# A change to a kernel

A Trainium2 kernel in raw Bass for eight cores. Each change is traced through the code before it is run; then its result is given, and at the end why.

## The inputs

From the reference program:

~~~python
D_MODEL = 1024
BATCH = 8
SEQ = 2048
DEPTH = 1
D_MIX = D_MODEL
FOX_HEADS = 8
FOX_HEAD_DIM = 64
FOX_WIDTH = FOX_HEADS * FOX_HEAD_DIM
MLSTM_HEADS = 4
MLSTM_HEAD_DIM = 128
MLSTM_WIDTH = MLSTM_HEADS * MLSTM_HEAD_DIM
MLSTM_CONV = 4
MLSTM_CHUNK = 64
Q_BLOCK = 128
IN_COLS = 3 * FOX_WIDTH + FOX_HEADS + 3 * MLSTM_WIDTH + 2 * MLSTM_HEADS + MLSTM_WIDTH
D_FF = 2816
FFN_CONV = 3
N_MOD = 6
EPS = 1e-6
def setup_inputs(seed: int = 0) -> dict:
    key = jax.random.key(seed)
    ks = jax.random.split(key, 24)
    f32 = jnp.float32
    nrm = lambda k, shape: jax.random.normal(k, shape, f32)
    x = nrm(ks[0], (BATCH, SEQ, D_MODEL))
    c = nrm(ks[1], (BATCH, D_MODEL))
    w_ada = nrm(ks[2], (DEPTH, D_MODEL, N_MOD * D_MODEL)) * (0.5 * D_MODEL ** -0.5)
    b_ada = 0.02 * nrm(ks[3], (DEPTH, N_MOD * D_MODEL))
    g_pre_mix = 1.0 + 0.05 * nrm(ks[4], (DEPTH, D_MODEL))
    g_post_mix = 1.0 + 0.05 * nrm(ks[5], (DEPTH, D_MODEL))
    w_in = nrm(ks[6], (DEPTH, D_MODEL, IN_COLS)) * D_MODEL ** -0.5
    b_gate = jnp.concatenate([
        3.0 + 0.5 * nrm(ks[7], (DEPTH, FOX_HEADS)),
        0.1 * nrm(ks[8], (DEPTH, MLSTM_HEADS)),
        3.0 + 0.5 * nrm(ks[9], (DEPTH, MLSTM_HEADS))],
        axis=-1)
    mlstm_conv_w = nrm(ks[10], (DEPTH, MLSTM_CONV, 2 * MLSTM_WIDTH)) * MLSTM_CONV ** -0.5
    mlstm_conv_b = 0.02 * nrm(ks[11], (DEPTH, 2 * MLSTM_WIDTH))
    g_mlstm_head = 1.0 + 0.05 * nrm(ks[12], (DEPTH, MLSTM_WIDTH))
    w_out = nrm(ks[13], (DEPTH, D_MIX, D_MODEL)) * D_MIX ** -0.5
    g_pre_ffn = 1.0 + 0.05 * nrm(ks[14], (DEPTH, D_MODEL))
    g_post_ffn = 1.0 + 0.05 * nrm(ks[15], (DEPTH, D_MODEL))
    w_up = nrm(ks[16], (DEPTH, D_MODEL, 2 * D_FF)) * D_MODEL ** -0.5
    ffn_conv_w = nrm(ks[17], (DEPTH, FFN_CONV, 2 * D_FF)) * FFN_CONV ** -0.5
    ffn_conv_b = 0.02 * nrm(ks[18], (DEPTH, 2 * D_FF))
    w_down = nrm(ks[19], (DEPTH, D_FF, D_MODEL)) * D_FF ** -0.5
    return {"x": x, "c": c, "w_ada": w_ada, "b_ada": b_ada, "g_pre_mix": g_pre_mix,
            "g_post_mix": g_post_mix, "w_in": w_in, "b_gate": b_gate, "mlstm_conv_w": mlstm_conv_w,
            "mlstm_conv_b": mlstm_conv_b, "g_mlstm_head": g_mlstm_head, "w_out": w_out,
            "g_pre_ffn": g_pre_ffn, "g_post_ffn": g_post_ffn, "w_up": w_up, "ffn_conv_w": ffn_conv_w,
            "ffn_conv_b": ffn_conv_b, "w_down": w_down}
~~~

## The kernel

This version passes the check below. Parts that the changes do not touch are left out, as marked.

~~~python
import math
from contextlib import ExitStack
import numpy as np
import concourse.bass as bass
import concourse.mybir as mybir
from concourse.bass_utils import run_bass_kernel_spmd
F32 = mybir.dt.float32
BF16 = mybir.dt.bfloat16
AF = mybir.ActivationFunctionType
ALU = mybir.AluOpType
NCORES = 8
SEQ = 2048
DM = 1024
# ... lines 14 to 19 stand in the diff
C_GOM = 64
C_GPF = 72
C_GOF = 80
C_MCW = 88
C_MCB = 120
C_GMH = 128
C_FCW = 132
C_FCB = 264
C_BG = 308
NSM = 324
def build_nc(debug_taps=False):
    nc = bass.Bass("TRN2", target_bir_lowering=False)
# ... lines 32 to 40 left out
    d_wada = nc.dram_tensor("wada", [48 * 128, 1024], F32, kind="ExternalInput").ap()
    d_smalls = nc.dram_tensor("smalls", [128, NSM], F32, kind="ExternalInput").ap()
    d_consts = nc.dram_tensor("consts", [128, 512], F32, kind="ExternalInput").ap()
    d_out = nc.dram_tensor("out", [SEQ, DM], F32, kind="ExternalOutput").ap()
    d_bc = nc.dram_tensor("bcs", [4, 1024], F32)
    d_x1 = nc.dram_tensor("x1s", [SEQ, DM], F32).ap()
    pe, act, dve, pool, sp = nc.tensor, nc.scalar, nc.vector, nc.gpsimd, nc.sync
    def xblk(d, blk):
        return d.rearrange("(c p) t -> p c t", p=128)[:, :, blk * 512:(blk + 1) * 512]
    with ExitStack() as st:
        def sem(name):
            return st.enter_context(nc.semaphore(name))
        def sbt(stack, name, F, dt):
            return stack.enter_context(nc.sbuf_tensor("sb_" + name, [128, F], dt))
        def AP(t, F, off, dims, p0=0, npart=128):
            return bass.AP(t, p0 * F + off, [[F, npart]] + [list(d) for d in dims])
        PSALL = st.enter_context(nc.psum_tensor("ps", [128, 4096], F32))
        PS = [PSALL[:, i * 512:(i + 1) * 512] for i in range(8)]
        smalls = sbt(st, "smalls", NSM, F32)
        cf = sbt(st, "cf", 512, F32)
# ... lines 61 to 63 left out
        cs_bf = sbt(st, "cs_bf", 8, BF16)
        modT = sbt(st, "modT", 48, F32)
        der = sbt(st, "der", 32, F32)
# ... lines 67 to 69 left out
        BCE = sbt(st, "BCE", 1024, F32)
        ident_f = cf[:, 0:128]
        tri_f = cf[:, 128:256]
        ones_f = cf[:, 256:384]
        ident_b = cb[:, 0:128]
        ones_b = cb[:, 256:384]
        trineg_b = cb[:, 384:512]
        s_stage = sem("stage_ended")
        s_const = sem("pool_constants")
        s_small = sem("dma_smalls")
        s_cf = sem("dma_cf")
# ... lines 81 to 86 stand in the diff
        s_der2 = sem("dve_der2")
        stages = [0]
        def end_stage():
            stages[0] += 1
            for e in (pe, act, dve, pool, sp):
                e.drain().then_inc(s_stage, 1)
                e.wait_ge(s_stage, 5 * stages[0])
        def hblk(c, blk):
            return BIGA[:, c * 2048 + blk * 512: c * 2048 + (blk + 1) * 512]
# ... lines 96 to 110 stand in the diff
            j = MODJ[s]
            dve.wait_ge(s_modps, s + 1)
            dve.tensor_tensor(modT[:, j:j + 1], PS[bank][:, 0:1],
                              smalls[:, C_BADA + j:C_BADA + j + 1], ALU.add).then_inc(s_mod, 1)
        with ExitStack() as phB:
            OT = sbt(phB, "OT", 8 * 2048, BF16)
            CS = sbt(phB, "CS", 256, F32)
            AI = sbt(phB, "AI", 64, F32)
            FW = sbt(phB, "FW", 12416, BF16)
            OTF = OT[:].bitcast(F32)
            XB = [OTF[:, i * 4096:(i + 1) * 4096] for i in range(2)]
            WTM = FW[:, 0:8192]
            WM = [FW[:, 8192 + i * 1024: 8192 + (i + 1) * 1024] for i in range(4)]
# ... lines 124 to 129 stand in the diff
                ch = 8 + n % 8
                pool.dma_start(out=WM[n % 4], in_=d_wfm[ch * 128:(ch + 1) * 128, :]).then_inc(s_wm[n % 4], 16)
            with ExitStack() as ph:
                WA = [sbt(ph, f"wa{i}", 1024, BF16) for i in range(4)]
                GT = sbt(ph, "GT", 256, F32)
# ... lines 135 to 145 stand in the diff
                s_ln = sem("act_lnA")
                s_rstd = sem("act_rstdA")
                s_xn = sem("dve_xnA")
# ... lines 149 to 162 stand in the diff
                s_gcum = sem("pe_gate_sums")
                s_s = sem("pe_scores")
                s_exp = sem("act_p")
# ... lines 166 to 218 stand in the diff
                        i = pe.matmul(PS[4 + blk % 2], onesD[:, :], SQ[:, kc * 512:(kc + 1) * 512],
                                      start=(kc == 0), stop=(kc == 7))
                    i.then_inc(s_ssum, 1)
                def pe_bank(n):
# ... lines 223 to 231 stand in the diff
                def pe_proj(blk, s):
                    bank = pe_bank(12 * blk + s)
                    if s < 8:
                        ch = s // 2 + (4 if s % 2 == 0 else 0)
                        if blk == 0:
                            pe.wait_ge(s_w[ch], 16)
                        for kc in range(8):
                            if s == 0:
                                pe.wait_ge(s_h, 8 * blk + kc + 1)
                            i = pe.matmul(bank, W[ch][:, kc * 128:(kc + 1) * 128], hblk(kc, blk),
                                          start=(kc == 0), stop=(kc == 7))
                        i.then_inc(s_kps if s % 2 == 0 else s_qps, 1)
                    else:
                        tt = blk * 4 + s - 8
                        if tt == 0:
                            pe.wait_ge(s_wtv, 16)
                        for kc in range(8):
                            i = pe.matmul(bank, BIGA[:, kc * 2048 + tt * 128: kc * 2048 + (tt + 1) * 128],
                                          WTV[:, kc * 528: kc * 528 + 512], start=(kc == 0), stop=(kc == 7))
                        i.then_inc(s_vps, 1)
                def pe_gates(blk):
                    if blk == 0:
                        pe.wait_ge(s_mod, 16)
                    for tt in range(blk * 4, blk * 4 + 4):
                        for kc in range(8):
                            i = pe.matmul(PS[6][:, tt * 16:(tt + 1) * 16],
                                          BIGA[:, kc * 2048 + tt * 128: kc * 2048 + (tt + 1) * 128],
                                          WTV[:, kc * 528 + 512: kc * 528 + 528], start=(kc == 0), stop=(kc == 7))
                    i.then_inc(s_gps, 1)
                def pe_f():
# ... lines 262 to 268 stand in the diff
                        if blk == 3:
                            pe.wait_ge(s_h, 8 * (blk + 1))
# ... lines 271 to 277 stand in the diff
                                pe.wait_ge(s_ga, 2)
# ... lines 279 to 324 stand in the diff
                        act.wait_ge(s_ssum, blk)
                    act.activation(SQ[:, 0:4096], XB[blk % 2], AF.Square).then_inc(s_sq, 1)
                def act_rstd(blk):
                    act.wait_ge(s_ssum, blk + 1)
                    if blk:
                        act.wait_ge(s_xn, 8 * blk)
                    act.activation(RSTD[:, 0:512], PS[4 + blk % 2], AF.Ln, bias=kcol[:, 0:1]).then_inc(s_ln, 1)
                    act.wait_ge(s_ln, blk + 1)
                    act.activation(RSTD[:, 0:512], RSTD[:, 0:512], AF.Exp, scale=-0.5).then_inc(s_rstd, 1)
                def act_q(blk, ch):
                    bank = PS[(12 * blk + 2 * ch + 1) % 4]
                    act.wait_ge(s_qps, 4 * blk + ch + 1)
                    for hh in range(2):
                        hq = 2 * ch + hh
                        act.activation(QZ[hh * 64:(hh + 1) * 64, hq * 2048 + blk * 512: hq * 2048 + (blk + 1) * 512],
                                       bank[hh * 64:(hh + 1) * 64, :], AF.Identity, scale=0.125).then_inc(s_qz, 1)
                def act_f():
                    act.wait_ge(s_small, 16)
                    act.activation(cs_bf[:], smalls[:, C_C:C_C + 8], AF.Silu).then_inc(s_cs, 1)
# ... lines 344 to 375 stand in the diff
                    dve.tensor_tensor(xs, xs, RSTD[:, 0:512], ALU.mult).then_inc(s_xn, 1)
                def dve_h(blk, c):
                    dve.wait_ge(s_xn, blk * 8 + c + 1)
                    dve.tensor_scalar(hblk(c, blk), XB[blk % 2][:, c * 512:(c + 1) * 512], der[:, c:c + 1], modT[:, c:c + 1],
                                      ALU.mult, ALU.add).then_inc(s_h, 1)
                def dve_norm(blk, c):
                    if c < 8:
                        dve_xn(blk, c)
                    if c >= 1:
# ... lines 385 to 396 stand in the diff
                    dve.wait_ge(s_g, 1)
                    dve.tensor_tensor(AP(GX, 256, 0, [[16, 16], [1, 16]]), AP(GT, 256, 0, [[16, 16], [1, 16]]),
                                      AP(smalls, NSM, C_BG, [[0, 16], [1, 16]]), ALU.add).then_inc(s_g, 1)
                    dve.memset(OFFS[:, 0:16], 0.0).then_inc(s_g, 1)
                def dve_gates2():
                    dve.wait_ge(s_gcum, 1)
                    for j in range(16):
                        dve.wait_ge(s_g, 3 + j)
# ... lines 405 to 439 stand in the diff
                        dve_h(0, c)
                    for blk in range(4):
                        if blk == 3:
# ... lines 443 to 486 stand in the diff
                act_f()
                dve_f()
                end_stage()
            WOR = sbt(phB, "WOR", 8192, BF16)
            WO = WOR
# ... lines 492 to 498 stand in the diff
                ACM = [WORF[:, i * 1024:(i + 1) * 1024] for i in range(3)]
                SIG = [WORF[:, 3072 + i * 512: 3584 + i * 512] for i in range(2)]
# ... lines 501 to 514 left out
                RWP = [sbt(ph, f"RWP{i}", 100, F32) for i in range(2)]
# ... lines 516 to 544 left out
                s_pv = sem("pe_pv")
# ... lines 546 to 573 left out
                def pool_m():
# ... lines 575 to 579 left out
                    for i in range(3):
                        pool.memset(AP(V[i], 516, 128, [[129, 4], [1, 1]]), 1.0).then_inc(s_cinit, 1)
                    for half in range(2):
                        for i in range(8):
# ... lines 584 to 590 left out
                            pool.tensor_scalar(sg, sg, 0.5, 0.5, ALU.mult, ALU.add).then_inc(s_sg, 1)
# ... lines 592 to 594 left out
                            pool.tensor_tensor(GP[:, i * 512:(i + 1) * 512], sg, GMB[:], ALU.mult).then_inc(s_gp, 1)
# ... lines 596 to 616 left out
                def pool_cd(c):
                    if c:
                        pool.wait_ge(s_ct, c)
                    pool.tensor_tensor(h129(CD[:]), h129(CT[:]), bc4(GE, 256, DECAY + (c + 1) * 4, 129),
                                       ALU.mult).then_inc(s_cd, 1)
                def pool_vw(c):
# ... lines 623 to 625 left out
                    pool.tensor_tensor(h129(VW[c % 2][:]), h129(V[c % 3][:]), bc4(GE, 256, WGN + c * 4, 129),
                                       ALU.mult).then_inc(s_vw, 1)
                def pool_wk(c):
                    if c >= 2:
                        pool.wait_ge(s_p, c - 1)
                    pool.tensor_tensor(h4(WK[c % 2][:]), AP(cf, 512, 128, [[0, 4], [1, 128]]), bc4(GE, 256, WG + c * 4, 128),
# ... lines 632 to 641 stand in the diff
                    half, p = n // 8, n % 2
                    pe.wait_ge(s_wm[n % 4], 16 * (n // 4 + 1))
# ... lines 644 to 651 left out
                    for b2 in range(2):
                        for kc in range(8):
                            i = pe.matmul(PS[2 * p + b2], WM[n % 4][:, kc * 128:(kc + 1) * 128], hblk(kc, 2 * half + b2),
                                          start=(kc == 0), stop=(kc == 7))
                    i.then_inc(s_mps, 1)
                def pe_o(t):
# ... lines 658 to 663 left out
                    for kc in range(8):
                        i = pe.matmul(PS[4 + t % 2], BIGA[:, kc * 2048 + t * 128: kc * 2048 + (t + 1) * 128],
                                      WTM[:, kc * 1024 + 512: (kc + 1) * 1024], start=(kc == 0), stop=(kc == 7))
                    i.then_inc(s_mops, 1)
                def pe_v(t):
                    if t:
                        pe.wait_ge(s_mv, t)
                    for kc in range(8):
                        i = pe.matmul(PS[0], BIGA[:, kc * 2048 + t * 128: kc * 2048 + (t + 1) * 128],
                                      WTM[:, kc * 1024: kc * 1024 + 512], start=(kc == 0), stop=(kc == 7))
                    i.then_inc(s_mvp, 1)
                def pe_yt(c):
# ... lines 676 to 678 left out
                    for h in range(4):
                        i = pe.matmul(PS[3].bitcast(BF16)[:, h * 128:(h + 1) * 128], Y[c % 2][:, h * 128:(h + 1) * 128], ident_b,
                                      is_transpose=True)
                    i.then_inc(s_ytp, 1)
                def pe_m():
                    for half in range(2):
                        c0 = half * 8
                        for i8 in range(8):
# ... lines 687 to 691 left out
                            if half == 0 and i8 == 0:
                                pe.matmul(PS[7][0:64, 0:128], AI[:, 0:64], ident_f, is_transpose=True).then_inc(s_gcp, 1)
# ... lines 694 to 710 left out
                        for c in range(c0, c0 + 8):
# ... lines 712 to 721 left out
                            for h in range(4):
# ... lines 723 to 727 left out
                                i = pe.matmul(DEN[:, h:h + 1], q_h, c_h[:, 128:129], start=False, stop=True,
                                              skip_group_check=True)
                            i.then_inc(s_pv, 1)
                            if c < 15:
                                pe.wait_ge(s_kt, c + 1)
                                pe.wait_ge(s_vw, c + 1)
                                for h in range(4):
                                    i = pe.matmul(dcol(h), KT[c % 2][:, h * 128:(h + 1) * 128],
                                                  VW[c % 2][:, h * 129:(h + 1) * 129], start=True, stop=True,
                                                  skip_group_check=True)
# ... lines 738 to 755 left out
                def pe_kt(c):
                    if c:
                        pe.wait_ge(s_kt, c)
                    for h in range(4):
                        i = pe.matmul(PS[2].bitcast(BF16)[:, h * 128:(h + 1) * 128],
                                      QKm[:, (4 + h) * 2048 + c * 128: (4 + h) * 2048 + (c + 1) * 128], ident_b,
                                      is_transpose=True)
                    i.then_inc(s_ktp, 1)
                def act_conv(n):
                    p, ch = n % 2, n % 8
                    act.wait_ge(s_mps, n + 1)
# ... lines 767 to 770 left out
                    act.activation(ACM[n % 3], PSALL[:, 1024 * p: 1024 * (p + 1)], AF.Identity,
                                   bias=smalls[:, C_MCB + ch: C_MCB + ch + 1],
                                   scale=smalls[:, C_MCW + ch * 4 + 3: C_MCW + ch * 4 + 4]).then_inc(s_macc, 1)
                def act_silu(n):
                    half, ch = n // 8, n % 8
# ... lines 776 to 778 left out
                def act_tanh(t):
# ... lines 780 to 782 left out
                    act.activation(SIG[t % 2], PS[4 + t % 2], AF.Tanh, scale=0.5).then_inc(s_sig, 1)
                def act_v(c):
# ... lines 785 to 787 left out
                    act.activation(AP(V[c % 3], 516, 0, [[129, 4], [1, 128]]), h4(PS[0]), AF.Copy).then_inc(s_mv, 1)
                def act_cb(c):
                    act.wait_ge(s_ct, c + 1)
                    act.activation(CB[c % 2][:], CT[:], AF.Copy).then_inc(s_cb2, 1)
                def act_sq(c):
# ... lines 793 to 795 left out
                    act.activation(SQ4[c % 2][:], PS[4 + c % 2], AF.Square, scale=128.0 ** -0.5).then_inc(s_sqm, 1)
                def act_r(c):
# ... lines 798 to 800 left out
                    act.activation(RR[:, c * 4:(c + 1) * 4], RR[:, c * 4:(c + 1) * 4], AF.Exp, scale=-0.5).then_inc(s_rr, 1)
                def act_ot(c):
                    act.wait_ge(s_ytp, c + 1)
                    act.activation(AP(OT, 16384, 4 * 2048 + c * 128, [[2048, 4], [1, 128]]),
                                   h4(PS[3].bitcast(BF16)[:, 0:512]), AF.Copy).then_inc(s_ot, 1)
# ... lines 806 to 848 left out
                def dve_taps(n):
                    half, p, ch = n // 8, n % 2, n % 8
# ... lines 851 to 866 left out
                def dve_g_b():
# ... lines 868 to 870 left out
                    for k in range(4):
                        src, dst, sh = RWP[k % 2], RWP[(k + 1) % 2], 4 * 2 ** k
# ... lines 873 to 962 left out
            def pool_wu(w):
                ch = up_chunk(w)
# ... lines 965 to 967 left out
            with ExitStack() as ph:
# ... lines 969 to 1014 left out
                def pe_htrans(t):
# ... lines 1016 to 1021 left out
                    for c in range(8):
                        ii = pe.matmul(PS[6 + t % 2].bitcast(BF16)[:, c * 128:(c + 1) * 128], HB[t % 3][:, c * 128:(c + 1) * 128],
                                       ident_b, is_transpose=True)
# ... lines 1025 to 1092 left out
        with ExitStack() as ph:
# ... lines 1094 to 1096 left out
            with ExitStack() as ph2:
# ... lines 1098 to 1133 left out
                def act_acc(w, hf):
                    ch, o = up_chunk(w), 2048 * (w % 2)
# ... lines 1136 to 1138 left out
                    act.activation(ACC[w % 3][:, hf * 1024:(hf + 1) * 1024], PSALL[:, o + hf * 1024: o + (hf + 1) * 1024],
                                   AF.Identity, bias=smalls[:, C_FCB + ch: C_FCB + ch + 1],
                                   scale=smalls[:, C_FCW + ch * 3 + 2: C_FCW + ch * 3 + 3]).then_inc(s_acc, 1)
# ... lines 1142 to 1243 left out
    K, N = w.shape
# ... lines 1245 to 1301 left out
~~~

## The check

Each version is built for the chip and then run in the instruction-level simulator with its race detector on. The run must end, and the outputs must be finite and agree with the reference within bounds. A version can fail by a data race, a semaphore race, a deadlock, NaN or inf, wrong values, a read of memory that it has not written, or a refusal by the build. The simulator fills memory that was never written with NaN and refuses most reads of bytes that still belong to an earlier tile.

## Change 1, to the kernel above

~~~diff
--- before.py
+++ after.py
@@ -14,6 +14,8 @@
 DFF = 2816
 EPS = 1e-6
 NEG = -30000.0
+NVA = 64 + 16 * 512 + 64
+BF16_ONE_PAIR = 1.0 + 0x3F80 / 2.0 ** 23
 C_C = 0
 C_BADA = 8
 C_GPM = 56
@@ -81,6 +83,7 @@
         s_cb = sem("dma_cb")
         s_cs = sem("act_silu_c")
         s_wa = [sem(f"dma_wa{i}") for i in range(4)]
+        s_wb = [sem(f"dma_wb{i}") for i in range(16)]
         s_modps = sem("pe_mod")
         s_mod = sem("dve_mod")
         s_der = sem("dve_der")
@@ -96,15 +99,21 @@
         MODJ = list(range(8, 16)) + list(range(8)) + list(range(16, 48))
         def pool_mod(s):
             j = MODJ[s]
-            if s >= 4:
+            if s >= 20:
                 pool.wait_ge(s_modps, s - 3)
             pool.dma_start(out=WA[s % 4][:], in_=d_wada[j * 128:(j + 1) * 128, :]).then_inc(s_wa[s % 4], 16)
         def pe_mod(s, bank):
-            pe.wait_ge(s_wa[s % 4], 16 * (s // 4 + 1))
-            if s >= 2:
+            if s < 16:
+                pe.wait_ge(s_wb[s], 16)
+                wt = WB[s]
+            else:
+                pe.wait_ge(s_wa[s % 4], 16 * (s // 4 - 3))
+                wt = WA[s % 4][:]
+            if 2 <= s < 16:
                 pe.wait_ge(s_mod, s - 1)
+            col = max(0, s - 16)
             for kc in range(8):
-                i = pe.matmul(PS[bank][:, 0:1], WA[s % 4][:, kc * 128:(kc + 1) * 128], cs_bf[:, kc:kc + 1],
+                i = pe.matmul(PS[bank][:, col:col + 1], wt[:, kc * 128:(kc + 1) * 128], cs_bf[:, kc:kc + 1],
                               start=(kc == 0), stop=(kc == 7))
             i.then_inc(s_modps, 1)
         def dve_mod(s, bank):
@@ -124,6 +133,7 @@
             s_wtm = sem("dma_wtm")
             s_wm = [sem(f"dma_wm{i}") for i in range(4)]
             s_mps = sem("pe_mproj")
+            s_bcw = sem("dma_bc_out")
             def pool_wm(n):
                 if n >= 4:
                     pool.wait_ge(s_mps, n - 3)
@@ -135,11 +145,12 @@
                 GX = sbt(ph, "GX", 256, F32)
                 SPc = sbt(ph, "SPc", 256, F32)
                 OFFS = sbt(ph, "OFFS", 17 * 16, F32)
-                MID = sbt(ph, "MID", 128, F32)
-                BIASF = sbt(ph, "BIASF", 1024, F32)
-                QK = sbt(ph, "QKf", 4 * 2048, BF16)
+                R1 = sbt(ph, "R1", 128, F32)
+                SPL = sbt(ph, "SPL", 384, BF16)
+                KZ = sbt(ph, "KZ", 8 * 2048, BF16)
                 QZ = AR
-                VA = sbt(ph, "VA", 16 * 1024, BF16)
+                VA = sbt(ph, "VA", NVA, BF16)
+                WB = [KZ[:, i * 1024:(i + 1) * 1024] for i in range(16)]
                 s_xb = [sem(f"dma_xb{i}") for i in range(2)]
                 s_sq = sem("act_sqA")
                 s_ssum = sem("pe_ssumA")
@@ -149,14 +160,17 @@
                 s_h = sem("dve_hA")
                 s_wtv = sem("dma_wtv")
                 s_w = [sem(f"dma_wq{i}") for i in range(8)]
-                s_zero = sem("dve_qz_va_init")
+                s_zero = sem("dve_qz_zero")
+                s_kz = sem("pool_kz_fixed_rows")
+                s_rowps = sem("pe_cs_rows")
+                s_rows = sem("act_cs_rows")
+                s_aug = sem("dma_cs_rows")
                 s_qps = sem("pe_q")
                 s_kps = sem("pe_k")
                 s_qz = sem("act_qz")
                 s_k = sem("dve_k")
                 s_vps = sem("pe_v")
                 s_va = sem("act_va")
-                s_vd = sem("dve_va")
                 s_gps = sem("pe_gates")
                 s_g = sem("dve_gate_steps")
                 s_ga = sem("act_gate_steps")
@@ -166,53 +180,99 @@
                 s_o = sem("pe_o")
                 s_rd = sem("dve_recip")
                 s_on = sem("dve_o")
-                LA = 3
-                items = [(h, qb, j) for h in range(8) for qb in range(8) for j in range(2 * qb + 2)]
-                G_CS, G_END = 21, 39
-                def mod_due(idx):
-                    return idx % 17 == 5 and idx // 17 < 32
+                G_CS, G_END = 20, 24
+                groups, blocks = [], []
+                for h in range(8):
+                    for qb in range(4):
+                        b = len(blocks)
+                        blocks.append((h, qb))
+                        for j in range(0, 4 * qb, 2):
+                            groups.append((h, b, [(j, 0, 512, 0), (j + 1, 512, 512, 0)]))
+                        groups.append((h, b, [(4 * qb, 0, 512, 0), (4 * qb + 1, 512, 384, 128)]))
+                        groups.append((h, b, [(4 * qb + 2, 0, 256, 256), (4 * qb + 3, 256, 128, 384)]))
+                def mod_due(g):
+                    return g % 3 == 1 and g // 3 < 32
+                def scores(g):
+                    return PSALL[:, (g % 2) * 1024:(g % 2) * 1024 + 1024]
+                def width(g):
+                    return sum(t[2] for t in groups[g][2])
+                def v_ones(h, j):
+                    o = 64 + j * 512 + h * 64
+                    if h % 2 == 0:
+                        return AP(VA, NVA, o, [[NVA - 64 - o, 2], [1, 64]])
+                    return AP(VA, NVA, 0, [[o, 2], [1, 64]])
+                ROWPS = PSALL[:, 2048:3072].bitcast(BF16)
                 with ExitStack() as phW:
                     SQ = sbt(phW, "sqA", 4096, BF16)
                     RSTD = BCE
                     WTV = FW[:, 8192:12416]
                     W = [FW[:, i * 1024:(i + 1) * 1024] for i in range(8)]
-                PT = [sbt(ph, f"ptf{i}", 256, BF16) for i in range(4)]
-                RD = [sbt(ph, f"rdf{i}", 256, F32) for i in range(2)]
+                PT = [sbt(ph, f"ptf{i}", 1024, BF16) for i in range(3)]
+                RD = [sbt(ph, f"rdf{i}", 512, F32) for i in range(2)]
+                ROWS = sbt(ph, "csrows", 2048, BF16)
+                KZF = KZ[:].bitcast(F32)
+                QZF = QZ[:].bitcast(F32)
+                def heads4(t, p0, n, parity):
+                    return t[p0:p0 + n, :].rearrange("p (c l) -> p c l", l=2048)[:, :, parity * 1024:(parity + 1) * 1024]
+                def pool_fixed_rows():
+                    n = 0
+                    for parity in range(2):
+                        pa = 64 - parity * 64
+                        for t, p0, cnt, v in ((KZF, pa, 64, 0.0), (KZF, pa, 3, BF16_ONE_PAIR), (QZF, pa + 32, 3, BF16_ONE_PAIR)):
+                            if n:
+                                pool.wait_ge(s_kz, n)
+                            pool.memset(heads4(t, p0, cnt, parity), v).then_inc(s_kz, 1)
+                            n += 1
                 def pool_f():
                     pool.memset(kcol[:, 0:1], EPS).then_inc(s_const, 1)
                     pool.memset(kcol[:, 1:2], -0.5 * math.log(128.0)).then_inc(s_const, 1)
                     pool.memset(kcol[:, 2:3], 1.0).then_inc(s_const, 1)
-                    for s in range(4):
-                        pool_mod(s)
+                    for s in range(16):
+                        pool.dma_start(out=WB[s], in_=d_wada[MODJ[s] * 128:(MODJ[s] + 1) * 128, :]).then_inc(s_wb[s], 16)
                     pool.memset(onesD[:], 2.0 ** -10).then_inc(s_const, 1)
                     pool.memset(onesH[:], 2.0 ** -7).then_inc(s_const, 1)
-                    for s in range(4, 16):
-                        pool_mod(s)
                     for n, ch in enumerate((4, 0, 5, 1, 6, 2, 7, 3)):
-                        if n == 2:
-                            pool.wait_ge(s_xb[1], 16)
                         pool.dma_start(out=W[ch], in_=d_wfm[ch * 128:(ch + 1) * 128, :]).then_inc(s_w[ch], 16)
                     pool.dma_start(out=WTV, in_=d_wtv).then_inc(s_wtv, 16)
                     pool.dma_start(out=cb[:], in_=d_consts).then_inc(s_cb, 16)
+                    pool.wait_ge(s_modps, 16)
+                    pool.wait_ge(s_zero, 10)
+                    pool_fixed_rows()
+                    pool.wait_ge(s_va, 4)
+                    for s in range(16, 20):
+                        pool_mod(s)
                     pool.wait_ge(s_qps, 16)
                     pool.wait_ge(s_kps, 16)
                     pool.wait_ge(s_vps, 16)
                     pool.wait_ge(s_gps, 4)
                     for n in range(4):
                         pool_wm(n)
+                    for s in range(20, 48):
+                        pool_mod(s)
                     pool.dma_start(out=WTM, in_=d_wtm).then_inc(s_wtm, 16)
-                    for s in range(16, 48):
-                        pool_mod(s)
                 def sp_f():
                     sp.dma_start(out=smalls[:], in_=d_smalls).then_inc(s_small, 16)
                     for blk in range(4):
                         if blk == 1:
-                            sp.dma_start(out=cf[:], in_=d_consts).then_inc(s_cf, 16)
-                            sp.wait_ge(s_modps, 12)
+                            sp.wait_ge(s_w[0], 16)
                         if blk >= 2:
                             sp.wait_ge(s_h, 8 * (blk - 1))
                         sp.dma_start(out=XB[blk % 2].rearrange("p (c t) -> p c t", c=8),
                                      in_=xblk(d_xT, blk)).then_inc(s_xb[blk % 2], 16)
+                    sp.dma_start(out=cf[:], in_=d_consts).then_inc(s_cf, 16)
+                    sp.wait_ge(s_kz, 6)
+                    sp.wait_ge(s_qz, 32)
+                    for h in range(8):
+                        pa = 64 - (h % 2) * 64
+                        if h == 0:
+                            sp.wait_ge(s_rows, 2)
+                        sp.dma_start(out=QZ[pa:pa + 3, h * 2048:(h + 1) * 2048], in_=ROWS[3 * h:3 * h + 3, :]).then_inc(s_aug, 16)
+                        sp.dma_start(out=KZ[pa + 32:pa + 35, h * 2048:(h + 1) * 2048],
+                                     in_=ROWS[32 + 3 * h:35 + 3 * h, :]).then_inc(s_aug, 16)
+                    sp.wait_ge(s_der2, 4)
+                    for v, (src, c0) in enumerate([(der, 8), (der, 16), (modT, 24), (der, 24)]):
+                        sp.dma_start(out=bass.AP(d_bc, v * 1024, [[1, 128], [128, 8]]), in_=src[:, c0:c0 + 8],
+                                     allow_slow_non_contiguous=True).then_inc(s_bcw, 16)
                 def pe_ssum(blk):
                     pe.wait_ge(s_sq, blk + 1)
                     for kc in range(8):
@@ -223,9 +283,9 @@
                     if n >= 4:
                         blk, s = (n - 4) // 12, (n - 4) % 12
                         if s >= 8:
-                            pe.wait_ge(s_vd, 4 * blk + s - 7)
+                            pe.wait_ge(s_va, 4 * blk + s - 7)
                         elif s % 2 == 0:
-                            pe.wait_ge(s_k, 4 * blk + s // 2 + 1)
+                            pe.wait_ge(s_k, 2 * (4 * blk + s // 2 + 1))
                         else:
                             pe.wait_ge(s_qz, 2 * (4 * blk + s // 2 + 1))
                     return PS[n % 4]
@@ -262,7 +322,7 @@
                     pe.wait_ge(s_cs, 1)
                     for s in range(16):
                         pe_mod(s, 6 + (s % 2))
-                        if s == 9:
+                        if s == 7:
                             pe.wait_ge(s_const, 5)
                             pe_ssum(0)
                     for blk in range(4):
@@ -271,7 +331,7 @@
                             pe_gates(3)
                         for s in range(12):
                             pe_proj(blk, s)
-                            if blk < 3 and s == 2:
+                            if blk < 3 and s == (7 if blk == 0 else 2):
                                 pe_ssum(blk + 1)
                             if blk == 3 and s == 2:
                                 pe.wait_ge(s_cf, 16)
@@ -279,46 +339,55 @@
                                 pe.wait_ge(s_g, 1)
                                 pe.matmul(PS[6][:, 0:256], tri_f, SPc[:, 0:256], start=True, stop=True)
                                 pe.matmul(PS[7][:, 0:256], ones_f, SPc[:, 0:256], start=True, stop=True).then_inc(s_gcum, 1)
+                            if blk == 3 and s == 7:
+                                pe_rows()
                         if blk < 3:
                             pe_gates(blk)
-                    pe.wait_ge(s_k, 16)
+                    pe.wait_ge(s_k, 32)
                     pe.wait_ge(s_qz, 32)
                     pe.wait_ge(s_va, 16)
-                    pe.wait_ge(s_vd, 16)
+                    pe.wait_ge(s_aug, 256)
+                    for g in range(2):
+                        pe_scores(g)
+                    for g in range(len(groups)):
+                        if g + 2 < len(groups):
+                            pe_scores(g + 2)
+                        pe_pv(g)
+                        if mod_due(g):
+                            pe_mod(16 + g // 3, 7)
+                def pe_rows():
                     pe.wait_ge(s_cb, 16)
-                    for idx in range(len(items) + LA):
-                        if idx < len(items):
-                            h, qb, j = items[idx]
-                            last = (j == 2 * qb + 1)
-                            diag = (j >= 2 * qb)
-                            q0 = qb * 256 + (128 if last else 0)
-                            nq = 128 if last else 256
-                            if idx >= 4:
-                                pe.wait_ge(s_exp, idx - 3)
-                            i = pe.matmul(PS[idx % 4][:, 0:nq],
-                                          QK[:, (h // 2) * 2048 + j * 128: (h // 2) * 2048 + (j + 1) * 128],
-                                          QZ[:, h * 2048 + q0: h * 2048 + q0 + nq], start=True, stop=(not diag))
-                            if diag:
-                                i = pe.matmul(PS[idx % 4][:, 0:128], ident_b, trineg_b, start=False, stop=True)
-                            i.then_inc(s_s, 1)
-                        if idx >= LA:
-                            ib = idx - LA
-                            h, qb, j = items[ib]
-                            last = (j == 2 * qb + 1)
-                            nq = 128 if last else 256
-                            oc0 = 128 if last else 0
-                            pe.wait_ge(s_exp, ib + 1)
-                            if j == 0 and h * 8 + qb >= 2:
-                                pe.wait_ge(s_on, h * 8 + qb - 1)
-                            i = pe.matmul(PS[4 + (qb % 2)][:, oc0:oc0 + nq],
-                                          VA[:, (j * 8 + h) * 128:(j * 8 + h + 1) * 128], PT[ib % 4][:, 0:nq],
-                                          start=(j == 0), stop=last)
-                            if last:
-                                i.then_inc(s_o, 1)
-                        if mod_due(idx):
-                            if idx // 17 == 0:
-                                pe.wait_ge(s_g, G_CS)
-                            pe_mod(16 + idx // 17, 6 + ((idx // 17) % 2))
+                    pe.wait_ge(s_g, G_END)
+                    pe.wait_ge(s_ln, 4)
+                    for tt in range(16):
+                        i = pe.matmul(ROWPS[0:24, tt * 128:(tt + 1) * 128], SPL[:, tt * 24:(tt + 1) * 24], ident_b,
+                                      is_transpose=True)
+                    i.then_inc(s_rowps, 1)
+                def pe_scores(g):
+                    h, b, tiles = groups[g]
+                    q_first = blocks[b][1] * 512
+                    if g >= 2:
+                        pe.wait_ge(s_exp, g - 1)
+                    for j, off, nq, q0 in tiles:
+                        diag = (j * 128 == q_first + q0)
+                        i = pe.matmul(scores(g)[:, off:off + nq], KZ[:, h * 2048 + j * 128: h * 2048 + (j + 1) * 128],
+                                      QZ[:, h * 2048 + q_first + q0: h * 2048 + q_first + q0 + nq],
+                                      start=True, stop=(not diag), skip_group_check=True)
+                        if diag and j >= 4 * blocks[b][1]:
+                            i = pe.matmul(scores(g)[:, off:off + 128], ident_b, trineg_b, start=False, stop=True,
+                                          skip_group_check=True)
+                    i.then_inc(s_s, 1)
+                def pe_pv(g):
+                    h, b, tiles = groups[g]
+                    pe.wait_ge(s_exp, g + 1)
+                    for j, off, nq, q0 in tiles:
+                        if j == 0 and b >= 3:
+                            pe.wait_ge(s_on, b - 2)
+                        last = (q0 == 384)
+                        i = pe.matmul(PS[4 + b % 3][:, q0:q0 + nq], v_ones(h, j), PT[g % 3][:, off:off + nq],
+                                      start=(j == 0), stop=last, skip_group_check=True)
+                        if last:
+                            i.then_inc(s_o, 1)
                 def act_square(blk):
                     act.wait_ge(s_xb[blk % 2], 16 * (blk // 2 + 1))
                     if blk:
@@ -344,32 +413,35 @@
                     act.wait_ge(s_const, 5)
                     act_square(0)
                     act_rstd(0)
-                    act.wait_ge(s_zero, 16)
+                    act.wait_ge(s_zero, 8)
                     for blk in range(4):
-                        if blk < 3:
+                        if blk in (1, 2):
                             act_square(blk + 1)
-                        else:
+                        if blk == 3:
                             act.wait_ge(s_g, 2)
                             act.activation(SPc[:, 0:256], GX[:, 0:256], AF.Exp, scale=-1.0).then_inc(s_ga, 1)
                             act.wait_ge(s_ga, 1)
                             act.activation(SPc[:, 0:256], SPc[:, 0:256], AF.Ln, bias=kcol[:, 2:3]).then_inc(s_ga, 1)
                         act_q(blk, 0)
-                        if blk < 3:
+                        if blk in (1, 2):
                             act_rstd(blk + 1)
-                        for ch in range(1, 4):
+                        act_q(blk, 1)
+                        if blk == 0:
+                            act_square(1)
+                        for ch in range(2, 4):
                             act_q(blk, ch)
+                        if blk == 0:
+                            act_rstd(1)
+                        if blk == 3:
+                            act.wait_ge(s_rowps, 1)
+                            act.activation(ROWS[0:24, :], ROWPS[0:24, :], AF.Copy, scale=-1.0).then_inc(s_rows, 1)
+                            act.activation(ROWS[32:56, :], ROWPS[0:24, :], AF.Copy).then_inc(s_rows, 1)
                         for tt in range(blk * 4, blk * 4 + 4):
                             act.wait_ge(s_vps, tt + 1)
-                            act.activation(AP(VA, 16384, tt * 1024, [[256, 4], [1, 64]]),
-                                           AP(PSALL, 4096, (tt % 4) * 512, [[128, 4], [1, 64]]), AF.Copy).then_inc(s_va, 1)
-                    act.wait_ge(s_g, G_END)
-                    for idx in range(len(items)):
-                        h, qb, j = items[idx]
-                        nq = 128 if j == 2 * qb + 1 else 256
-                        bcol = j * 64 + qb * 8 + h
-                        act.wait_ge(s_s, idx + 1)
-                        act.activation(PT[idx % 4][:, 0:nq], PS[idx % 4][:, 0:nq], AF.Exp,
-                                       bias=BIASF[:, bcol:bcol + 1]).then_inc(s_exp, 1)
+                            act.activation(VA[:, 64 + tt * 512: 64 + (tt + 1) * 512], PS[tt % 4], AF.Copy).then_inc(s_va, 1)
+                    for g in range(len(groups)):
+                        act.wait_ge(s_s, g + 1)
+                        act.activation(PT[g % 3][:, 0:width(g)], scores(g)[:, 0:width(g)], AF.Exp).then_inc(s_exp, 1)
                 def dve_xn(blk, c):
                     dve.wait_ge(s_rstd, blk + 1)
                     xs = XB[blk % 2][:, c * 512:(c + 1) * 512]
@@ -385,12 +457,10 @@
                         dve_h(blk, c - 1)
                 def dve_kcopy(blk, ch):
                     dve.wait_ge(s_kps, 4 * blk + ch + 1)
-                    dve.tensor_copy(QK[:, ch * 2048 + blk * 512: ch * 2048 + (blk + 1) * 512],
-                                    PS[(12 * blk + 2 * ch) % 4]).then_inc(s_k, 1)
-                def dve_vcopy(tt):
-                    dve.wait_ge(s_va, tt + 1)
-                    dve.tensor_copy(AP(VA, 16384, tt * 1024 + 128 + 64, [[256, 4], [1, 64]]),
-                                    AP(PSALL, 4096, (tt % 4) * 512 + 64, [[128, 4], [1, 64]])).then_inc(s_vd, 1)
+                    for hh in range(2):
+                        hk = 2 * ch + hh
+                        dve.tensor_copy(KZ[hh * 64:(hh + 1) * 64, hk * 2048 + blk * 512: hk * 2048 + (blk + 1) * 512],
+                                        PS[(12 * blk + 2 * ch) % 4][hh * 64:(hh + 1) * 64, :]).then_inc(s_k, 1)
                 def dve_gates1():
                     dve.wait_ge(s_gps, 4)
                     dve.tensor_copy(GT[:, 0:256], PS[6][:, 0:256]).then_inc(s_g, 1)
@@ -405,35 +475,45 @@
                         dve.tensor_tensor(OFFS[:, (j + 1) * 16:(j + 2) * 16], PS[7][:, j * 16:(j + 1) * 16],
                                           OFFS[:, j * 16:(j + 1) * 16], ALU.add).then_inc(s_g, 1)
                     dve.wait_ge(s_g, 19)
-                    dve.tensor_tensor(AP(MID, 128, 0, [[16, 8], [1, 16]]), AP(OFFS, 272, 0, [[32, 8], [1, 16]]),
-                                      AP(OFFS, 272, 32, [[32, 8], [1, 16]]), ALU.add).then_inc(s_g, 1)
                     dve.tensor_tensor(CS[:, 0:256], PS[6][:, 0:256], OFFS[:, 0:256], ALU.add).then_inc(s_g, 1)
+                    cs_f = AP(CS, 256, 0, [[16, 16], [1, 8]])
+                    r1 = AP(R1, 128, 0, [[8, 16], [1, 8]])
+                    hi, mid, lo = [AP(SPL, 384, r, [[24, 16], [3, 8]]) for r in range(3)]
                     dve.wait_ge(s_g, 20)
-                    dve.tensor_scalar(MID[:, 0:128], MID[:, 0:128], 0.5, None, ALU.mult).then_inc(s_g, 1)
-                def dve_gates3():
+                    dve.tensor_copy(hi, cs_f).then_inc(s_g, 1)
+                    dve.wait_ge(s_g, 21)
+                    dve.tensor_tensor(r1, cs_f, hi, ALU.subtract).then_inc(s_g, 1)
                     dve.wait_ge(s_g, 22)
-                    for j in range(16):
-                        dve.tensor_tensor(AP(BIASF, 1024, j * 64, [[8, 8], [1, 8]]),
-                                          AP(CS, 256, j * 16, [[0, 8], [1, 8]]),
-                                          AP(MID, 128, 0, [[16, 8], [1, 8]]), ALU.subtract).then_inc(s_g, 1)
+                    dve.tensor_copy(mid, r1).then_inc(s_g, 1)
+                    dve.wait_ge(s_g, 23)
+                    dve.tensor_tensor(lo, r1, mid, ALU.subtract).then_inc(s_g, 1)
                 def dve_gates4():
                     dve.tensor_tensor(AP(AI, 64, 0, [[4, 16], [1, 4]]), AP(CS, 256, 12, [[16, 16], [1, 4]]),
                                       AP(GX, 256, 8, [[16, 16], [1, 4]]), ALU.add).then_inc(s_g, 1)
+                def dve_der2():
+                    dve.wait_ge(s_modps, 48)
+                    dve.tensor_tensor(modT[:, 16:48], PS[7][:, 0:32], smalls[:, C_BADA + 16:C_BADA + 48],
+                                      ALU.add).then_inc(s_der2, 1)
+                    dve.wait_ge(s_der2, 1)
+                    dve.tensor_tensor(der[:, 8:16], modT[:, 16:24], smalls[:, C_GOM:C_GOM + 8], ALU.mult).then_inc(s_der2, 1)
+                    dve.scalar_tensor_tensor(der[:, 16:24], modT[:, 32:40], 1.0, smalls[:, C_GPF:C_GPF + 8],
+                                             ALU.add, ALU.mult).then_inc(s_der2, 1)
+                    dve.tensor_tensor(der[:, 24:32], modT[:, 40:48], smalls[:, C_GOF:C_GOF + 8], ALU.mult).then_inc(s_der2, 1)
                 def dve_f():
                     dve.wait_ge(s_small, 16)
+                    for hq in range(8):
+                        dve.memset(QZ[:, hq * 2048:(hq + 1) * 2048].bitcast(F32), 0.0).then_inc(s_zero, 1)
+                    for o in (0, NVA - 64):
+                        dve.memset(VA[:, o:o + 64], 1.0).then_inc(s_zero, 1)
                     for s in range(16):
                         dve_mod(s, 6 + (s % 2))
-                        if s < 8:
-                            dve.memset(QZ[:, s * 2048:(s + 1) * 2048].bitcast(F32), 0.0).then_inc(s_zero, 1)
-                        else:
-                            dve.memset(VA[:, (s - 8) * 2048:(s - 7) * 2048], 1.0).then_inc(s_zero, 1)
                         if s == 8:
                             dve.wait_ge(s_mod, 8)
                             dve.scalar_tensor_tensor(der[:, 0:8], modT[:, 8:16], 1.0, smalls[:, C_GPM:C_GPM + 8],
                                                      ALU.add, ALU.mult).then_inc(s_der, 1)
-                        if s >= 12:
-                            dve_xn(0, 2 * s - 24)
-                            dve_xn(0, 2 * s - 23)
+                        if s >= 11 and s < 15:
+                            dve_xn(0, 2 * s - 22)
+                            dve_xn(0, 2 * s - 21)
                     dve.wait_ge(s_der, 1)
                     dve.wait_ge(s_mod, 16)
                     for c in range(8):
@@ -443,44 +523,34 @@
                             dve_gates1()
                         dve_kcopy(blk, 0)
                         dve_kcopy(blk, 1)
-                        if blk < 3:
+                        if blk == 0:
+                            dve_kcopy(0, 2)
+                            dve_kcopy(0, 3)
+                            for u in range(9):
+                                dve_norm(1, u)
+                        elif blk < 3:
                             dve_norm(blk + 1, 0)
                             dve_norm(blk + 1, 1)
                             dve_kcopy(blk, 2)
                             dve_norm(blk + 1, 2)
                             dve_norm(blk + 1, 3)
                             dve_kcopy(blk, 3)
-                            for u in range(4):
-                                dve_norm(blk + 1, 4 + u)
-                                dve_vcopy(blk * 4 + u)
-                            dve_norm(blk + 1, 8)
+                            for u in range(4, 9):
+                                dve_norm(blk + 1, u)
                         else:
                             dve_gates2()
                             dve_kcopy(blk, 2)
                             dve_kcopy(blk, 3)
-                            dve_gates3()
-                            for u in range(4):
-                                dve_vcopy(blk * 4 + u)
                             dve_gates4()
-                    for idx in range(len(items) + LA):
-                        if idx >= LA:
-                            h, qb, j = items[idx - LA]
-                            c, p0, rd, bn = h // 2, (h % 2) * 64, qb % 2, h * 8 + qb
-                            if j == 2 * qb + 1:
-                                dve.wait_ge(s_o, bn + 1)
-                                dve.reciprocal(RD[rd][p0:p0 + 64, 0:256],
-                                               PS[4 + rd][64 - p0:128 - p0, 0:256]).then_inc(s_rd, 1)
-                                dve.wait_ge(s_rd, bn + 1)
-                                dve.tensor_tensor(OT[p0:p0 + 64, c * 2048 + qb * 256: c * 2048 + (qb + 1) * 256],
-                                                  PS[4 + rd][p0:p0 + 64, 0:256], RD[rd][p0:p0 + 64, 0:256],
-                                                  ALU.mult).then_inc(s_on, 1)
-                        if mod_due(idx):
-                            dve_mod(16 + idx // 17, 6 + ((idx // 17) % 2))
-                    dve.wait_ge(s_mod, 48)
-                    dve.tensor_tensor(der[:, 8:16], modT[:, 16:24], smalls[:, C_GOM:C_GOM + 8], ALU.mult).then_inc(s_der2, 1)
-                    dve.scalar_tensor_tensor(der[:, 16:24], modT[:, 32:40], 1.0, smalls[:, C_GPF:C_GPF + 8],
-                                             ALU.add, ALU.mult).then_inc(s_der2, 1)
-                    dve.tensor_tensor(der[:, 24:32], modT[:, 40:48], smalls[:, C_GOF:C_GOF + 8], ALU.mult).then_inc(s_der2, 1)
+                    for b, (h, qb) in enumerate(blocks):
+                        c, p0, ob = h // 2, (h % 2) * 64, PS[4 + b % 3]
+                        dve.wait_ge(s_o, b + 1)
+                        dve.reciprocal(RD[b % 2][p0:p0 + 64, :], ob[64 - p0:128 - p0, :]).then_inc(s_rd, 1)
+                        dve.wait_ge(s_rd, b + 1)
+                        dve.tensor_tensor(OT[p0:p0 + 64, c * 2048 + qb * 512: c * 2048 + (qb + 1) * 512],
+                                          ob[p0:p0 + 64, :], RD[b % 2][p0:p0 + 64, :], ALU.mult).then_inc(s_on, 1)
+                        if b == 21:
+                            dve_der2()
                 pool_f()
                 sp_f()
                 pe_f()
@@ -492,7 +562,6 @@
             WORF = WOR[:].bitcast(F32)
             s_wo = [sem(f"dma_wo{m}") for m in range(8)]
             BC = [sbt(phB, f"BC{v}", 1024, F32) for v in range(3)] + [BCE]
-            s_bcw = sem("dma_bc_out")
             s_bc = sem("dma_bc_in")
             with ExitStack() as ph:
                 QKm = AR
@@ -632,10 +701,8 @@
                                        ALU.mult).then_inc(s_wk, 1)
                 def sp_m():
                     sp.dma_start(out=GMB[:], in_=bass.AP(d_gmh, 0, [[0, 128], [1, 512]])).then_inc(s_gmb, 16)
-                    for v, (src, c0) in enumerate([(der, 8), (der, 16), (modT, 24), (der, 24)]):
-                        sp.dma_start(out=bass.AP(d_bc, v * 1024, [[1, 128], [128, 8]]), in_=src[:, c0:c0 + 8],
-                                     allow_slow_non_contiguous=True).then_inc(s_bcw, 16)
                     sp.wait_ge(s_bcw, 64)
+                    sp.wait_ge(s_mps, 4)
                     for v in range(4):
                         sp.dma_start(out=BC[v][:], in_=bass.AP(d_bc, v * 1024, [[0, 128], [1, 1024]])).then_inc(s_bc, 16)
                 def pe_qk(n):
~~~

### Trace

1. The hunks, in order.
- Constants: `NVA` = 8320 and `BF16_ONE_PAIR`.
- Sixteen semaphores `s_wb`.
- `pool_mod`/`pe_mod`: s<16 uses `WB`; s≥16 uses `WA`, with bank 7 columns 0..31 from s=16.
- `s_bcw` moves up.
- Tiles: `R1`, `SPL`, `KZ` (16384 bf16) and `VA` (8320 bf16); `MID`, `BIASF` and `QK` go.
- Semaphores `s_kz`, `s_rowps`, `s_rows`, `s_aug` arrive; `s_vd` goes.
- `groups`/`blocks`, `ROWPS` (banks 4 and 5), larger `PT`/`RD`, `ROWS`.
- `pool_fixed_rows`, a new `pool_f` order, and `sp_f` with row DMAs and the `d_bc` stores.
- PE: `pe_bank` counts, `pe_rows`, `pe_scores`, `pe_pv`.
- ACT: reordered norm steps, whole V copies, row copies, exp without bias.
- DVE: K copy by halves, a three-way split of CS, `dve_der2`, blocks of 512 queries.
- `sp_m`: stores removed, wait on `s_mps` 4 added.

2. Fixed rows. 1.0 is 0x3F800000; adding 0x3F80/2^23 gives bits 0x3F803F80, two bf16 ones. `heads4` views 8192 fp32 as 4×2048 and takes 1024 at `parity*1024`, so heads 2c+parity. For even heads pa=64: KZ rows 64..127 zero, 64..66 one, QZ rows 96..98 one. The data of even heads lies on rows 0..63. Odd heads mirror this. The product adds Q rows pa..pa+2 times one, plus KZ rows pa+32.. times one. `ROWS[0:24]` carries -CS to Q and `ROWS[32:56]` carries +CS to K. CS sums softplus(-x) = -log f, so the score gains CS_k-CS_q, the decay wanted. Every other row outside the data rows has a zero on both sides.

3. Does anything overwrite WB in KZ early? WB fills all 16 slots of 1024. Pool memsets follow `pool.wait_ge(s_modps, 16)`. K copies follow `s_kps`, raised by PE after its mod matmuls, and the Trainium skill's tensor-engine page says MATMULs complete in program order. `s_wb[s]` guards each load. Closed.

4. QZ and VA initialisation. DVE raises `s_zero` eight times for QZ, then twice for VA's edges. ACT needs 8, Pool 10. The memsets on one tile are chained by `s_kz`. PE reads VA's ones after `s_aug` 256, whose issuer waited `s_kz` 6, after `s_zero` 10. The row DMAs also come after the zeros. `s_aug` gets 8·2·16 = 256, only the full total being awaited.

5. `v_ones`. h=0, j=0: o=64, step 8320-128=8192, giving V then the ones at 8256. h=7, j=15: o=64+7680+448=8192, start 0, giving ones then V at 8192..8255. These steps fit the 16-bit step field. Even heads output V on rows 0..63 and sums on 64..127; `ob[64 - p0:128 - p0]` reads the sums. V writes 64..8255 cover every block.

6. `s_g` counts: gates1 gives 3, sixteen offsets give 19, CS 20, hi 21, r1 22, mid 23, lo 24 = `G_END`. Every dependent step waits. hi+mid+lo keeps about 24 bits. `dve_gates4` follows a wait on 20 for CS.

7. `pe_rows`: sixteen outputs of 24×128 bf16; tt 0..7 fill bank 4, 8..15 bank 5, each a contiguous even run. Banks 4 and 5 were last read by the Ln steps, covered by `s_ln` 4. SPL column tt*24+3h+r lands on row 3h+r. ACT reads after `s_rowps`. PE writes these banks next after `s_aug`, which follows `s_rows` 2. `ROWS` starts at partition 32 for the second copy, a quadrant boundary.

8. Could block 3 deadlock? PE reaches s=7 needing K copies (3,0), (3,1) and Q copies (3,0), (3,1). DVE makes both K copies before `dve_gates2`; `s_gcum` comes at s=2, after `s_ga` 2 from ACT's start of block 3. `pe_rows` waits for `s_g` 24, which needs no later K copy. ACT finishes Q 2 and 3 from s=5, 7, then waits for `s_rowps`. V tiles come after. No cycle.

9. Block 0: ACT does Q 0, Q 1, square(1), Q 2, Q 3, rstd(1), V. PE's ssum(1) comes after s=7, whose banks need only Q 1 and K 1. DVE does all four K copies before norm(1), so s=8, 10 are free. rstd(1) needs `s_xn` 8, raised earlier with xn pairs 0..7 at s=11..14. Those wait for rstd(0), fed by ssum(0) after mod 7. In block 1 the banks up to s=2, ahead of ssum(2), need only V copies of block 0. Bank wait factors of 2 match two K increments.

10. Loads. SP's wait on `s_w[0]` depends only on Pool's unblocked queue. `cf` moves late, but its first read waits for `s_cf`. `cb` is read after `s_cb`.

11. Scores and exp. There are 20 groups per head, 160 in all. Groups alternate banks 0-1 and 2-3; scores(g) waits `s_exp` ≥ g-1, so exp(g-2) is done. Widths 1024, 896, 384 are contiguous. In the 384 group two tiles share a bank: tile one's score and mask finish before tile two's start clears the bits, and the PSUM page says clearing leaves data. Masks sit on each tile's first 128 columns. `PT[g%3]` was last read by pv(g-3), issued before scores(g), which exp(g) awaits.

12. PV uses banks 4..6. b=3 waits `s_on` 1, so block 0 has left bank 4; b=31 waits 29, so block 28 has left bank 5. The j=0 tile covers all 512 columns with start, later tiles accumulate. Bank 6's last DVE read precedes `s_g` 24. Could RD be overwritten early, since `s_on` now lags one block? tt(b-2) reads RD before recip(b) writes it, and DVE has waited `s_rd` b, raised by recip(b-1), which sits behind tt(b-2) on a strict FIFO. The wait `dve.wait_ge(s_rd, b)` closes it.

13. Late mods: g=1,4,..,94 give s=16..47. `s//4 - 3` runs 1..8, matching eight loads per slot; pool_mod(20) waits `s_modps` 17. Columns 0..31 match modT 16..47. Block 21 ends at group 105, after g=94, so `dve_der2` cannot stall. Its DVE read of bank 7 waits for 48. `s_der2` reaches 4, and SP waits for 4.

14. Next stage: `s_bcw` reaches 64 before the BC loads; the `s_mps` 4 wait only delays them. WTM now loads after pool_mod(47), still behind `s_qps`, `s_kps`.

15. Space, bytes. Globals, with the six left-out tiles read as cb, onesD, onesH, kcol, BIGA, AR: about 74864. phB: 58880. ph: 63040. PT 6144 + RD 4096 + ROWS 4096 = 14336. Total about 211120 against about 208 KiB. It fits narrowly, some widths being inferred. PT and RD[0] reuse the 8192 bytes of `SQ`, last read by ssum(3), long before.

16. Operands: ACT Copy with `scale=-1.0` is new. The skill's ACTIVATE formula applies scale before the function, so it negates; nothing printed refuses it.

17. No fault is found. The riskiest access is PE's read of the shared KZ/QZ rows, closed by `pe.wait_ge(s_aug, 256)`; the thin space margin and the unseen lines are the residue. The forecast is a pass.

Verdict before the run: it passes the check (chance of passing: 83 in 100).

### Result

The version was refused by the build.

~~~text
AssertionError: matmul: the stationary operand (lhsT) lowers to [[8320, 128], [8192, 2], [1, 64]], which must be a [K, M] pattern with exactly one free dimension (got 3 dims including the partition dim); slice or rearrange lhsT so its free dims merge (the compiler back end: "RHS AP can only have one free dimension")
  line 1365, in kernel: _NC_CACHE["nc"] = build_nc()
  line 556, in build_nc: pe_f()
  line 355, in pe_f: pe_pv(g)
  line 387, in pe_pv: i = pe.matmul(PS[4 + b % 3][:, q0:q0 + nq], v_ones(h, j), PT[g % 3][:, off:off + nq],
~~~

## Trying a fix

The stationary operand [[8320, 128], [8192, 2], [1, 64]] comes from `v_ones(0, 0)`: 8320 is `NVA`, and `NVA - 64 - o` = 8320 - 128 = 8192 parts the V columns from the ones, leaving two free dimensions where one is allowed. Trace step 5 checked only addresses and steps. Padding `VA` would cost 7936 bytes of a thin margin, so V and sums become two matmuls of 64 columns. A build with that alone stopped at `s_xl` with "pop from an empty set": `sem` keeps every semaphore in `st`, and the change adds twenty (`s_wb`, `s_kz`, `s_rowps`, `s_rows`, `s_aug`) while dropping `s_vd`. Nineteen must go. The early loads share `s_wa`, four per semaphore and awaited at 64; `s_zero` takes over `s_kz`; `s_gcum` takes over `s_rowps` and `s_rows`.

~~~diff
--- before.py
+++ after.py
@@ -84,5 +84,4 @@
         s_cs = sem("act_silu_c")
         s_wa = [sem(f"dma_wa{i}") for i in range(4)]
-        s_wb = [sem(f"dma_wb{i}") for i in range(16)]
         s_modps = sem("pe_mod")
         s_mod = sem("dve_mod")
@@ -105,8 +104,8 @@
         def pe_mod(s, bank):
             if s < 16:
-                pe.wait_ge(s_wb[s], 16)
+                pe.wait_ge(s_wa[s // 4], 64)
                 wt = WB[s]
             else:
-                pe.wait_ge(s_wa[s % 4], 16 * (s // 4 - 3))
+                pe.wait_ge(s_wa[s % 4], 16 * (s // 4 + 1))
                 wt = WA[s % 4][:]
             if 2 <= s < 16:
@@ -162,7 +161,4 @@
                 s_w = [sem(f"dma_wq{i}") for i in range(8)]
                 s_zero = sem("dve_qz_zero")
-                s_kz = sem("pool_kz_fixed_rows")
-                s_rowps = sem("pe_cs_rows")
-                s_rows = sem("act_cs_rows")
                 s_aug = sem("dma_cs_rows")
                 s_qps = sem("pe_q")
@@ -197,9 +193,7 @@
                 def width(g):
                     return sum(t[2] for t in groups[g][2])
-                def v_ones(h, j):
+                def v_cols(h, j):
                     o = 64 + j * 512 + h * 64
-                    if h % 2 == 0:
-                        return AP(VA, NVA, o, [[NVA - 64 - o, 2], [1, 64]])
-                    return AP(VA, NVA, 0, [[o, 2], [1, 64]])
+                    return VA[:, o:o + 64]
                 ROWPS = PSALL[:, 2048:3072].bitcast(BF16)
                 with ExitStack() as phW:
@@ -221,6 +215,6 @@
                         for t, p0, cnt, v in ((KZF, pa, 64, 0.0), (KZF, pa, 3, BF16_ONE_PAIR), (QZF, pa + 32, 3, BF16_ONE_PAIR)):
                             if n:
-                                pool.wait_ge(s_kz, n)
-                            pool.memset(heads4(t, p0, cnt, parity), v).then_inc(s_kz, 1)
+                                pool.wait_ge(s_zero, 10 + n)
+                            pool.memset(heads4(t, p0, cnt, parity), v).then_inc(s_zero, 1)
                             n += 1
                 def pool_f():
@@ -229,5 +223,5 @@
                     pool.memset(kcol[:, 2:3], 1.0).then_inc(s_const, 1)
                     for s in range(16):
-                        pool.dma_start(out=WB[s], in_=d_wada[MODJ[s] * 128:(MODJ[s] + 1) * 128, :]).then_inc(s_wb[s], 16)
+                        pool.dma_start(out=WB[s], in_=d_wada[MODJ[s] * 128:(MODJ[s] + 1) * 128, :]).then_inc(s_wa[s // 4], 16)
                     pool.memset(onesD[:], 2.0 ** -10).then_inc(s_const, 1)
                     pool.memset(onesH[:], 2.0 ** -7).then_inc(s_const, 1)
@@ -261,10 +255,10 @@
                                      in_=xblk(d_xT, blk)).then_inc(s_xb[blk % 2], 16)
                     sp.dma_start(out=cf[:], in_=d_consts).then_inc(s_cf, 16)
-                    sp.wait_ge(s_kz, 6)
+                    sp.wait_ge(s_zero, 16)
                     sp.wait_ge(s_qz, 32)
                     for h in range(8):
                         pa = 64 - (h % 2) * 64
                         if h == 0:
-                            sp.wait_ge(s_rows, 2)
+                            sp.wait_ge(s_gcum, 4)
                         sp.dma_start(out=QZ[pa:pa + 3, h * 2048:(h + 1) * 2048], in_=ROWS[3 * h:3 * h + 3, :]).then_inc(s_aug, 16)
                         sp.dma_start(out=KZ[pa + 32:pa + 35, h * 2048:(h + 1) * 2048],
@@ -363,5 +357,5 @@
                         i = pe.matmul(ROWPS[0:24, tt * 128:(tt + 1) * 128], SPL[:, tt * 24:(tt + 1) * 24], ident_b,
                                       is_transpose=True)
-                    i.then_inc(s_rowps, 1)
+                    i.then_inc(s_gcum, 1)
                 def pe_scores(g):
                     h, b, tiles = groups[g]
@@ -385,6 +379,8 @@
                             pe.wait_ge(s_on, b - 2)
                         last = (q0 == 384)
-                        i = pe.matmul(PS[4 + b % 3][:, q0:q0 + nq], v_ones(h, j), PT[g % 3][:, off:off + nq],
-                                      start=(j == 0), stop=last, skip_group_check=True)
+                        p0 = (h % 2) * 64
+                        for r0, wt in ((p0, v_cols(h, j)), (64 - p0, VA[:, 0:64])):
+                            i = pe.matmul(PS[4 + b % 3][r0:r0 + 64, q0:q0 + nq], wt, PT[g % 3][:, off:off + nq],
+                                          start=(j == 0), stop=last, skip_group_check=True)
                         if last:
                             i.then_inc(s_o, 1)
@@ -434,7 +430,7 @@
                             act_rstd(1)
                         if blk == 3:
-                            act.wait_ge(s_rowps, 1)
-                            act.activation(ROWS[0:24, :], ROWPS[0:24, :], AF.Copy, scale=-1.0).then_inc(s_rows, 1)
-                            act.activation(ROWS[32:56, :], ROWPS[0:24, :], AF.Copy).then_inc(s_rows, 1)
+                            act.wait_ge(s_gcum, 2)
+                            act.activation(ROWS[0:24, :], ROWPS[0:24, :], AF.Copy, scale=-1.0).then_inc(s_gcum, 1)
+                            act.activation(ROWS[32:56, :], ROWPS[0:24, :], AF.Copy).then_inc(s_gcum, 1)
                         for tt in range(blk * 4, blk * 4 + 4):
                             act.wait_ge(s_vps, tt + 1)
~~~

Each stationary slice has one free dimension, and the two starts touch different quadrants. The semaphore total returns to that of the passing kernel. `s_wa` is awaited at 64 before Pool, behind `s_modps` 16, adds more. Pool's `s_zero` increments follow its wait for 10, and the later `s_gcum` increments follow `s_g` 24, hence DVE's wait for 1. The risks are a second matmul at partition 64, unseen users of the shared semaphores and some fault that the build hid. Chance of passing: 77 in 100.

The patched version passed the check.

The run confirms the two 64-column matmuls and the merged semaphores together. The build with the two matmuls alone stopped for want of a semaphore, the merged semaphores were not tried alone, and the patched version was not run on a chip. The line that makes `s_xl` stands in the left-out lines, so the printed code does not show the count at which that build stopped. The patch cures the fault. It gives up the single matmul per key tile and, for the first sixteen modulation loads, the wait per load. The ones at `NVA - 64` are now filled but unread. "Nineteen must go" is unproven: removing nineteen restores the passing kernel's count, but no run shows the least number.

## Why change 1 failed

The deciding rule comes from the message: a matmul's stationary operand, outside the DoubleRow modes, has its partitions and, once its free dims merge, exactly one free dimension. Two runs of 64 merge only at a step of 64. For even heads `NVA - 64 - o` is at least 128, and for odd heads `o` is at least 128, so no pair (h, j) could be built. Before the change V and its ones lay side by side in one slice of 128.

A second limit is a count. The Trainium skill's overview gives a NeuronCore 256 hardware semaphores (some are reserved), and `sem` enters each one in `st`, so a phase that ends returns none. Leaving out `s_vd` while adding twenty raised the total by nineteen; before the change the total fitted. Here, with `wait_ge` throughout, sharing is sound because each increment that a wait does not count is ordered after the increments that the wait counted, or after the wait itself.

On a chip. The build refuses this version, so no program exists and nothing reaches a chip.

On a chip. The build refuses this version, so no program exists and nothing reaches a chip.

The trace in hindsight. Step 5 is where it went wrong: "These steps fit the 16-bit step field." It had the two-run shape before it, then tested only step size and data placement. That a stationary operand may have two free dimensions was assumed unchecked. Step 16, on operand legality, examined only `scale=-1.0` and never returned to `v_ones`. Step 17's "No fault is found" is therefore false, and the access that it calls riskiest, PE's read of the KZ/QZ rows, is not the one that the build refused.

The printed code gave the warning. The old operand, `VA[:, (j * 8 + h) * 128:(j * 8 + h + 1) * 128]`, was one contiguous run, as is every other stationary operand whose slice is printed; `v_ones` was the only hand-built one among them with two free dimensions.

Step 1 listed the new semaphores and step 15 added up bytes, but no step added up semaphores. The base count cannot be read from the printed lines, yet the net growth can, and it was a risk to name beside the space margin.

To carry over. When a change replaces a contiguous matmul stationary operand with a hand-built access pattern, count its free dimensions after merging, for both parities and the extreme indices. A step that fits its field does not make the pattern a legal [K, M] operand. Count added semaphores as carefully as added bytes, above all where none is released before the kernel ends.
